# Feed-forward block: the semaphores of `Ffn` declared as explicit attributes

A Trainium2 kernel in raw Bass, reviewed for correctness before it was run.

## The reference

~~~python
import math
import jax, jax.numpy as jnp
from jax import lax
import numpy as np
D_MODEL = 1024
BATCH = 1
SEQ = 1024
DEPTH = 1
MIX_WIDTH = D_MODEL
HEAD_GROUP_DIM = 64
MLA_HEADS = 8
MLA_NOPE_DIM = 64
MLA_ROPE_DIM = 32
MLA_V_DIM = HEAD_GROUP_DIM
MLA_Q_RANK = 256
MLA_KV_RANK = 128
ROPE_THETA = 10000.0
Q_BLOCK = 128
HYENA_CHANNELS = MIX_WIDTH - MLA_HEADS * MLA_V_DIM
HYENA_GROUPS = HYENA_CHANNELS // HEAD_GROUP_DIM
HYENA_ORDER = 2
SHORT_CONV = 3
FILTER_BANDS = 16
FILTER_EMB = 2 * FILTER_BANDS + 1
FILTER_HIDDEN = 64
DECAY_TARGET = 1e-2
FAST_DECAY_PCT = 0.3
SLOW_DECAY_PCT = 1.5
MAX_DECAY = math.log(DECAY_TARGET) / FAST_DECAY_PCT
MIN_DECAY = math.log(DECAY_TARGET) / SLOW_DECAY_PCT
N_GROUPS = MLA_HEADS + HYENA_GROUPS
IN_COLS = MLA_Q_RANK + MLA_KV_RANK + MLA_ROPE_DIM + (HYENA_ORDER + 1) * HYENA_CHANNELS
IN_SPLITS = (MLA_Q_RANK, MLA_Q_RANK + MLA_KV_RANK, MLA_Q_RANK + MLA_KV_RANK + MLA_ROPE_DIM)
FFN_HIDDEN = 2816
FFN_RES = 0.5
EPS = 1e-6
kernel_name = 'hymba_mla_hyena_macaron'
def rmsnorm(x, g):
    xf = x.astype(jnp.float32)
    y = xf * lax.rsqrt(jnp.mean(xf * xf, axis=-1, keepdims=True) + EPS)
    return y.astype(x.dtype) * g
def swiglu(x, w_gate, w_up, w_down):
    return (jax.nn.silu(x @ w_gate) * (x @ w_up)) @ w_down
def rope_tables(seq):
    inv = 1.0 / (ROPE_THETA ** (jnp.arange(0, MLA_ROPE_DIM, 2, dtype=jnp.float32) / MLA_ROPE_DIM))
    ang = jnp.arange(seq, dtype=jnp.float32)[:, None] * inv[None, :]
    return jnp.cos(ang), jnp.sin(ang)
def apply_rope(x, cos, sin):
    half = x.shape[-1] // 2
    x1, x2 = x[..., :half], x[..., half:]
    cos = cos.astype(x.dtype)
    sin = sin.astype(x.dtype)
    return jnp.concatenate([x1 * cos - x2 * sin, x1 * sin + x2 * cos], axis=-1)
def mla(c_q, c_kv, k_rope, q_norm_g, w_uq, kv_norm_g, w_ukv):
    B, S, _ = c_q.shape
    q = (rmsnorm(c_q, q_norm_g) @ w_uq).reshape(B, S, MLA_HEADS, MLA_NOPE_DIM + MLA_ROPE_DIM)
    kv = (rmsnorm(c_kv, kv_norm_g) @ w_ukv).reshape(B, S, MLA_HEADS, MLA_NOPE_DIM + MLA_V_DIM)
    q_nope, q_pe = q[..., :MLA_NOPE_DIM], q[..., MLA_NOPE_DIM:]
    k_nope, v = kv[..., :MLA_NOPE_DIM], kv[..., MLA_NOPE_DIM:]
    cos, sin = rope_tables(S)
    q_pe = apply_rope(q_pe, cos[:, None, :], sin[:, None, :])
    k_pe = apply_rope(k_rope, cos, sin)
    scale = (MLA_NOPE_DIM + MLA_ROPE_DIM) ** -0.5
    q = jnp.concatenate([q_nope, q_pe], axis=-1) * scale
    k = jnp.concatenate([k_nope, jnp.broadcast_to(k_pe[:, :, None, :], (B, S, MLA_HEADS, MLA_ROPE_DIM))], axis=-1)
    n_blk = S // Q_BLOCK
    q_blocks = q.reshape(B, n_blk, Q_BLOCK, MLA_HEADS, q.shape[-1]).transpose(1, 0, 2, 3, 4)
    def attend(qb):
        s = jnp.einsum('bqhd,bkhd->bhqk', qb, k).astype(jnp.float32)
        p = jax.nn.softmax(s, axis=-1).astype(v.dtype)
        return jnp.einsum('bhqk,bkhd->bqhd', p, v)
    out = lax.map(attend, q_blocks)
    return out.transpose(1, 0, 2, 3, 4).reshape(B, S, MLA_HEADS * MLA_V_DIM)
def short_conv(u, w, b):
    S = u.shape[1]
    pad = SHORT_CONV // 2
    up = jnp.pad(u, ((0, 0), (pad, SHORT_CONV - 1 - pad), (0, 0)))
    y = b
    for tap in range(SHORT_CONV):
        y = y + up[:, tap:tap + S] * w[tap]
    return y
def hyena_filters(L, w1, b1, w2, b2, w3, freq):
    f32 = jnp.float32
    pos = jnp.arange(L, dtype=f32)
    t = pos / max(L - 1, 1)
    bands = jnp.linspace(1e-4, FILTER_BANDS - 1, FILTER_BANDS, dtype=f32)
    ang = (2.0 * math.pi * pos / L)[:, None] * bands[None, :]
    z = jnp.concatenate([t[:, None], jnp.cos(ang), -jnp.sin(ang)], axis=-1)
    fr = freq.astype(f32)
    h = jnp.sin(fr * (z @ w1.astype(f32) + b1.astype(f32)))
    h = jnp.sin(fr * (h @ w2.astype(f32) + b2.astype(f32)))
    h = h @ w3.astype(f32)
    deltas = jnp.abs(jnp.linspace(MIN_DECAY, MAX_DECAY, HYENA_CHANNELS, dtype=f32))
    decay = jnp.exp(-t[:, None] * deltas[None, :])
    h = h.reshape(L, HYENA_ORDER, 2, HYENA_CHANNELS) * decay[:, None, None, :]
    h_fwd, h_bwd = h[:, :, 0], h[:, :, 1]
    k = jnp.concatenate([h_fwd, jnp.zeros((1, HYENA_ORDER, HYENA_CHANNELS), f32), h_bwd[:0:-1]], axis=0)
    k = k / jnp.sum(jnp.abs(k), axis=0, keepdims=True)
    return jnp.fft.rfft(k, axis=0)
def fftconv(u, k_f, d):
    L = u.shape[1]
    uf32 = u.astype(jnp.float32)
    u_f = jnp.fft.rfft(uf32, n=2 * L, axis=1)
    y = jnp.fft.irfft(u_f * k_f[None], n=2 * L, axis=1)[:, :L]
    return (y + uf32 * d.astype(jnp.float32)).astype(u.dtype)
def hyena(u, conv_w, conv_b, w1, b1, w2, b2, w3, freq, d_skip):
    L = u.shape[1]
    u = short_conv(u, conv_w, conv_b)
    v, x1, x2 = jnp.split(u, HYENA_ORDER + 1, axis=-1)
    k_f = hyena_filters(L, w1, b1, w2, b2, w3, freq)
    z = fftconv(v, k_f[:, 0], d_skip[0]) * x1
    z = fftconv(z, k_f[:, 1], d_skip[1]) * x2
    return z
def setup_inputs(seed: int = 0) -> dict:
    key = jax.random.key(seed)
    ks = iter(jax.random.split(key, 40))
    def nrm(shape, scale):
        return jax.random.normal(next(ks), shape, jnp.float32) * scale
    def gain(shape):
        return 1.0 + nrm(shape, 0.02)
    L_ = DEPTH
    return {
        'x': nrm((BATCH, SEQ, D_MODEL), 1.0),
        'ffn1_norm_g': gain((L_, D_MODEL)),
        'ffn1_w_gate': nrm((L_, D_MODEL, FFN_HIDDEN), D_MODEL ** -0.5),
        'ffn1_w_up': nrm((L_, D_MODEL, FFN_HIDDEN), D_MODEL ** -0.5),
        'ffn1_w_down': nrm((L_, FFN_HIDDEN, D_MODEL), FFN_HIDDEN ** -0.5),
        'mix_norm_g': gain((L_, D_MODEL)),
        'w_in': nrm((L_, D_MODEL, IN_COLS), D_MODEL ** -0.5),
        'q_norm_g': gain((L_, MLA_Q_RANK)),
        'w_uq': nrm((L_, MLA_Q_RANK, MLA_HEADS * (MLA_NOPE_DIM + MLA_ROPE_DIM)), MLA_Q_RANK ** -0.5),
        'kv_norm_g': gain((L_, MLA_KV_RANK)),
        'w_ukv': nrm((L_, MLA_KV_RANK, MLA_HEADS * (MLA_NOPE_DIM + MLA_V_DIM)), MLA_KV_RANK ** -0.5),
        'hyena_conv_w': nrm((L_, SHORT_CONV, (HYENA_ORDER + 1) * HYENA_CHANNELS), SHORT_CONV ** -0.5),
        'hyena_conv_b': nrm((L_, (HYENA_ORDER + 1) * HYENA_CHANNELS), 0.01),
        'filt_w1': nrm((L_, FILTER_EMB, FILTER_HIDDEN), FILTER_EMB ** -0.5),
        'filt_b1': nrm((L_, FILTER_HIDDEN), 0.01),
        'filt_w2': nrm((L_, FILTER_HIDDEN, FILTER_HIDDEN), FILTER_HIDDEN ** -0.5),
        'filt_b2': nrm((L_, FILTER_HIDDEN), 0.01),
        'filt_w3': nrm((L_, FILTER_HIDDEN, HYENA_ORDER * 2 * HYENA_CHANNELS), FILTER_HIDDEN ** -0.5),
        'filt_freq': gain((L_, FILTER_HIDDEN)),
        'hyena_d': nrm((L_, HYENA_ORDER, HYENA_CHANNELS), 0.1),
        'head_norm_g': gain((L_, MIX_WIDTH)),
        'w_out': nrm((L_, MIX_WIDTH, D_MODEL), MIX_WIDTH ** -0.5),
        'ffn2_norm_g': gain((L_, D_MODEL)),
        'ffn2_w_gate': nrm((L_, D_MODEL, FFN_HIDDEN), D_MODEL ** -0.5),
        'ffn2_w_up': nrm((L_, D_MODEL, FFN_HIDDEN), D_MODEL ** -0.5),
        'ffn2_w_down': nrm((L_, FFN_HIDDEN, D_MODEL), FFN_HIDDEN ** -0.5),
        'final_norm_g': gain((D_MODEL,)),
    }
def reference(x, ffn1_norm_g, ffn1_w_gate, ffn1_w_up, ffn1_w_down, mix_norm_g, w_in,
              q_norm_g, w_uq, kv_norm_g, w_ukv, hyena_conv_w, hyena_conv_b,
              filt_w1, filt_b1, filt_w2, filt_b2, filt_w3, filt_freq, hyena_d,
              head_norm_g, w_out, ffn2_norm_g, ffn2_w_gate, ffn2_w_up, ffn2_w_down,
              final_norm_g):
    B, S, _ = x.shape
    for l in range(DEPTH):
        x = x + FFN_RES * swiglu(rmsnorm(x, ffn1_norm_g[l]), ffn1_w_gate[l], ffn1_w_up[l], ffn1_w_down[l])
        u = rmsnorm(x, mix_norm_g[l]) @ w_in[l]
        c_q, c_kv, k_rope, u_hy = jnp.split(u, IN_SPLITS, axis=-1)
        a = mla(c_q, c_kv, k_rope, q_norm_g[l], w_uq[l], kv_norm_g[l], w_ukv[l])
        h = hyena(u_hy, hyena_conv_w[l], hyena_conv_b[l], filt_w1[l], filt_b1[l],
                  filt_w2[l], filt_b2[l], filt_w3[l], filt_freq[l], hyena_d[l])
        mix = jnp.concatenate([a, h], axis=-1).reshape(B, S, N_GROUPS, HEAD_GROUP_DIM)
        mix = rmsnorm(mix, head_norm_g[l].reshape(N_GROUPS, HEAD_GROUP_DIM)).reshape(B, S, MIX_WIDTH)
        x = x + mix @ w_out[l]
        x = x + FFN_RES * swiglu(rmsnorm(x, ffn2_norm_g[l]), ffn2_w_gate[l], ffn2_w_up[l], ffn2_w_down[l])
    return rmsnorm(x, final_norm_g)
_drawn_inputs = setup_inputs
def setup_inputs(seed=0):
    import zlib
    import numpy as np
    out = dict(_drawn_inputs(seed))
    spreads = {}
    factors = {'ffn1_norm_g': 4.61,
     'q_norm_g': 5.572,
     'kv_norm_g': 2.914,
     'filt_b1': 8.0,
     'filt_b2': 6.018,
     'filt_freq': 6.108,
     'head_norm_g': 18.099,
     'ffn2_norm_g': 8.0,
     'final_norm_g': 7.833,
     'hyena_conv_b': 5.549}
    for name, (base, spread) in spreads.items():
        noise = np.random.default_rng([zlib.crc32(name.encode()), seed]).standard_normal(out[name].shape)
        drawn = base * np.exp(spread * noise) if base else spread * noise
        out[name] = __import__('jax').numpy.asarray(drawn.astype(out[name].dtype))
    for name, factor in factors.items():
        out[name] = (out[name] * factor).astype(out[name].dtype)
    return out
~~~

## The kernel before

This version passed the check below.

Parts that the change does not touch are left out, as marked.

~~~python
import math
from contextlib import ExitStack
import numpy as np
import concourse.bass as bass
import concourse.mybir as mybir
F32 = mybir.dt.float32
F32R = mybir.dt.float32r
ACT = mybir.ActivationFunctionType
ALU = mybir.AluOpType
AXX = mybir.AxisListType.X
P = 128
SEQ = 1024
D = 1024
KT = D // P
TT = SEQ // P
HALF = 512
FFN = 2816
EPS = 1e-6
Q_RANK, KV_RANK, ROPE = 256, 128, 32
HEADS, NOPE, VD = 8, 64, 64
QK = NOPE + ROPE
C = 512
HID = 64
BANDS = 16
EMB = 2 * BANDS + 1
WT = SEQ // 2 // P
GROUPS = 16
IN_COLS = Q_RANK + KV_RANK + ROPE + 3 * C
# ... lines 29 to 71 left out
class Chip:
    def __init__(self, nc, ctx):
# ... lines 74 to 77 left out
        self.ps = ctx.enter_context(nc.psum_tensor("ps", [P, 8 * HALF], F32))
# ... lines 79 to 88 left out
    def sem(self, name):
        self.sems.append(self.nc.alloc_semaphore(name=name))
# ... lines 91 to 108 left out
class FeatureNorm:
    def __init__(self, chip, tag, src, tiles, gain, hi, lo, squares, root, scaled, pair=0):
        self.nc, self.chip, self.src, self.tiles, self.gain = chip.nc, chip, src, tiles, gain
        self.hi, self.lo, self.squares, self.root, self.scaled, self.pair = hi, lo, squares, root, scaled, pair
        self.squared = chip.sem(f"{tag}_squared")
        self.summed = chip.sem(f"{tag}_summed")
        self.rooted = chip.sem(f"{tag}_rooted")
        self.rstd_ready = chip.sem(f"{tag}_rstd_ready")
        self.y_scaled = chip.sem(f"{tag}_y_scaled")
        self.hi_ready = chip.sem(f"{tag}_hi_ready")
        self.lo_ready = chip.sem(f"{tag}_lo_ready")
    def scalar(self, act, src_ready=None):
        nc = self.nc
# ... lines 122 to 160 left out
def filters_block(chip, dram, x_raw, x_loaded):
# ... lines 162 to 179 left out
    h2t = [chip.at(f"f_h2t{s}", 164 + 0.5 * s, [HID, P]) for s in range(2)]
    s = chip.sem
    loaded, w3_loaded, skip_loaded = s("f_loaded"), s("f_w3_loaded"), s("f_skip_loaded")
    linear, step, sine = s("f_linear"), s("f_step"), s("f_sine")
# ... lines 184 to 189 left out
    SPEC_STEPS = 5
    UNITS = 2 * WT
# ... lines 192 to 275 left out
                taps(0, 0)
                taps(1, 1)
                magnitudes(0, 0, True, False)
                with by_two(pe, 2, TT) as i:
                    taps(i, 0)
                    magnitudes(i - 1, 1, False, False)
                    taps(i + 1, 1)
                    magnitudes(i, 0, False, False)
                magnitudes(TT - 1, 1, False, True)
                pe.wait_ge(decayed, TT * (o + 1))
                pe.wait_ge(lo_ready, TT * (o + 1))
                def transform(wt, o=o):
                    for r in range(2):
                        pe.wait_ge(table_loaded[r], 16 * (WT * o + wt + 1))
                        if r == 0:
                            if not isinstance(wt, int):
                                pe.wait_ge(even_copied, WT * o + wt)
                        elif not isinstance(wt, int):
                            pe.wait_ge(spec_step, SPEC_STEPS * (WT * o + wt))
                        for tt in range(TT // 2):
                            for cs in range(2):
                                last = three_pass(nc, [chip.bank(2 * r + cs)], table[r][:, tt, cs, 0, :],
                                                  table[r][:, tt, cs, 1, :], [tap_hi[:, cs, r * (TT // 2) + tt, :]],
                                                  [tap_lo[:, cs, r * (TT // 2) + tt, :]], tt == 0, tt == TT // 2 - 1)
                        last.then_inc(table_used, 1)
                transform(0)
                with pe.Fori(1, WT) as wt:
                    transform(wt)
        @block.scalar
        def _(act):
            for layer in range(2):
                act.wait_ge(step, 7 * (layer + 1))
                nc.scalar.activation((h1, h2)[layer][:, :], arg[:, :], ACT.Sin).then_inc(sine, 1)
            for o in range(2):
                def tap(i, slot, dst, o=o):
                    act.wait_ge(decayed, TT * o + i + 1)
                    if o or not isinstance(i, int) or i >= 2:
                        act.wait_ge(mag_summed, TT * o + i - 1)
                    nc.scalar.activation(mag[slot][:, :], raw[slot][:, :], ACT.Abs).then_inc(mag_ready, 1)
                    act.wait_ge(mixed, 2 * (TT * o + i + 1))
                    nc.scalar.activation(dst, mixd[slot][:, :, :], ACT.Copy).then_inc(hi_ready, 1)
                if o == 1:
                    act.wait_ge(table_used, UNITS)
                tap(0, 0, tap_hi[:, :, 0, :])
                tap(1, 1, tap_hi[:, :, 1, :])
                with by_two(act, 2, TT) as i:
                    tap(i, 0, tap_hi[:, :, ds(i, 1), :].rearrange("p a b c -> p a (b c)"))
                    tap(i + 1, 1, tap_hi[:, :, ds(i + 1, 1), :].rearrange("p a b c -> p a (b c)"))
                def copy_even(wt, o=o):
                    act.wait_ge(table_used, UNITS * o + 2 * wt + 1)
                    if o or not isinstance(wt, int):
                        act.wait_ge(spec_step, SPEC_STEPS * (WT * o + wt))
                    nc.scalar.activation(even[:, :, :], chip.pair(0).rearrange("p (a c) -> p a c", a=2),
                                         ACT.Copy).then_inc(even_copied, 1)
                copy_even(0)
                with act.Fori(1, WT) as wt:
                    copy_even(wt)
        @block.vector
        def _(dve):
            for layer in range(2):
                at = 7 * layer
                dve.wait_ge(linear, layer + 1)
                if layer:
                    dve.wait_ge(sine, 1)
                nc.vector.tensor_scalar(arg[:, :], chip.pair(layer, HID), chip.fcol[:, layer:layer + 1],
                                        chip.fcol[:, 2:3], ALU.add, ALU.mult).then_inc(step, 1)
                dve.wait_ge(step, at + 1)
                nc.vector.tensor_scalar(turn[:, :], arg[:, :], turns, big, ALU.mult, ALU.add).then_inc(step, 1)
                dve.wait_ge(step, at + 2)
                nc.vector.tensor_scalar(turn[:, :], turn[:, :], big, None, ALU.subtract).then_inc(step, 1)
                for k, part in enumerate((c1, c2, c3)):
                    dve.wait_ge(step, at + 3 + k)
                    nc.vector.scalar_tensor_tensor(out=arg[:, :], in0=turn[:, :], scalar=-part, in1=arg[:, :],
                                                   op0=ALU.mult, op1=ALU.add).then_inc(step, 1)
                dve.wait_ge(step, at + 6)
                nc.vector.tensor_scalar(arg[:, :], arg[:, :], -pi, pi, ALU.max, ALU.min).then_inc(step, 1)
            dve.wait_ge(w3_loaded, 32)
            for o in range(2):
                def tap(i, slot, dec, hi, lo, o=o):
                    u = TT * o + i
                    again = bool(o) or not isinstance(i, int)
                    dve.wait_ge(taps_out, u + 1)
                    if again:
                        dve.wait_ge(mag_ready, u - 1)
                        dve.wait_ge(mixed, 2 * (u - 1))
                    nc.vector.tensor_tensor(raw[slot][:, :], chip.pair(slot), dec, ALU.mult).then_inc(decayed, 1)
                    dve.wait_ge(decayed, u + 1)
                    if again:
                        dve.wait_ge(hi_ready, u - 1)
                        dve.wait_ge(lo_ready, u - 1)
                    nc.vector.tensor_tensor(mixd[slot][:, 0, :], raw[slot][:, 0:C], raw[slot][:, C:2 * C],
                                            ALU.add).then_inc(mixed, 1)
                    nc.vector.tensor_tensor(mixd[slot][:, 1, :], raw[slot][:, 0:C], raw[slot][:, C:2 * C],
                                            ALU.subtract).then_inc(mixed, 1)
                    dve.wait_ge(mixed, 2 * (u + 1))
                    dve.wait_ge(hi_ready, u + 1)
                    nc.vector.tensor_tensor(lo, mixd[slot][:, :, :], hi, ALU.subtract).then_inc(lo_ready, 1)
                def tap_at(i, slot):
                    view = [t[:, :, ds(i, 1), :].rearrange("p a b c -> p a (b c)") for t in (tap_hi, tap_lo)]
                    tap(i, slot, decay[:, ds(i, 1), :].rearrange("p a c -> p (a c)"), view[0].bitcast(F32), view[1])
                for i in range(2):
                    tap(i, i, decay[:, i, :], tap_hi[:, :, i, :].bitcast(F32), tap_lo[:, :, i, :])
                with by_two(dve, 2, TT) as i:
                    tap_at(i, 0)
                    tap_at(i + 1, 1)
                dve.wait_ge(mag_summed, TT * (o + 1))
                if o == 1:
                    dve.wait_ge(spec_step, SPEC_STEPS * WT)
                nc.vector.reciprocal(rnorm[:, :], chip.bank(7)).then_inc(rnorm_ready, 1)
                dve.wait_ge(rnorm_ready, o + 1)
                dve.wait_ge(skip_loaded, 16 * (o + 1))
                def spectrum(wt, o=o):
                    u = WT * o + wt
                    at = SPEC_STEPS * u
                    dve.wait_ge(even_copied, u + 1)
                    dve.wait_ge(table_used, UNITS * o + 2 * wt + 2)
                    if o or not isinstance(wt, int):
                        dve.wait_ge(spec_stored, 16 * u)
                        dve.wait_ge(spec_step, at)
                    nc.vector.tensor_tensor(spec[:, 0:2, :], even[:, :, :],
                                            chip.pair(1).rearrange("p (a c) -> p a c", a=2), ALU.add).then_inc(spec_step, 1)
                    nc.vector.tensor_tensor(spec[:, 2, :], even[:, 0, :], chip.bank(2), ALU.subtract).then_inc(spec_step, 1)
                    nc.vector.tensor_tensor(spec[:, 3, :], chip.bank(3), even[:, 1, :], ALU.subtract).then_inc(spec_step, 1)
                    dve.wait_ge(spec_step, at + 3)
                    nc.vector.tensor_tensor(spec[:, :, :], spec[:, :, :],
                                            rnorm[:, :].unsqueeze(1).to_broadcast([P, 4, C]), ALU.mult).then_inc(spec_step, 1)
                    dve.wait_ge(spec_step, at + 4)
                    nc.vector.tensor_tensor(spec[:, 0:3:2, :], spec[:, 0:3:2, :],
                                            skip[:, :].unsqueeze(1).to_broadcast([P, 2, C]), ALU.add).then_inc(spec_step, 1)
                spectrum(0)
                with dve.Fori(1, WT) as wt:
                    spectrum(wt)
def input_block(chip, x_raw, x_loaded, xT, gain, x_hi, x_lo, prefetch):
    nc = chip.nc
    squares, root, scaled = norm_buffers(chip, "n1")
    norm = FeatureNorm(chip, "n1", xT, KT, gain, x_hi, x_lo, squares, root, scaled)
    turned, xT_ready = chip.sem("x_turned"), chip.sem("xT_ready")
    with nc.Block() as block:
        @block.sync
        def _(sp):
            prefetch(sp)
        @block.tensor
        def _(pe):
            pe.wait_ge(x_loaded, 16)
            for k in range(KT):
                if k >= 3:
                    pe.wait_ge(xT_ready, k - 2)
                for i in range(TT):
                    last = nc.tensor.transpose(chip.ps[:, (1 + k % 3) * 2 * HALF + i * P:(1 + k % 3) * 2 * HALF + (i + 1) * P],
                                               x_raw[:, i, k * P:(k + 1) * P], chip.ident[:, :])
                last.then_inc(turned, 1)
            norm.tensor(pe)
        @block.scalar
        def _(act):
            for k in range(KT):
                act.wait_ge(turned, k + 1)
                nc.scalar.activation(xT[:, k, :], chip.pair(1 + k % 3), ACT.Copy).then_inc(xT_ready, 1)
            norm.scalar(act, xT_ready)
        @block.vector
        def _(dve):
            dve.wait_ge(xT_ready, KT)
            norm.vector(dve)
def norm_buffers(chip, tag):
    return (chip.at(f"{tag}_squares", 168, [P, 2, SEQ]), chip.at(f"{tag}_root", 176, [P, SEQ]),
            chip.at(f"{tag}_scaled", 184, [P, 2, SEQ]))
def norm_block(chip, tag, xT, gain, x_hi, x_lo, prefetch, spill=None):
    nc = chip.nc
    squares, root, scaled = norm_buffers(chip, tag)
    norm = FeatureNorm(chip, tag, xT, KT, gain, x_hi, x_lo, squares, root, scaled)
    spilled = chip.sem(f"{tag}_spilled")
    with nc.Block() as block:
        @block.sync
        def _(sp):
            prefetch(sp)
            if spill is not None:
                sp.dma_start(spill, xT[:]).then_inc(spilled, 16)
                sp.wait_ge(spilled, 16)
        @block.tensor
        def _(pe):
            norm.tensor(pe)
        @block.scalar
        def _(act):
            norm.scalar(act)
        @block.vector
        def _(dve):
            norm.vector(dve)
class Ffn:
    STEPS = FFN // (2 * P)
    def __init__(self, chip, tag, w_gate, w_up, w_down, xT, x_hi, x_lo):
        self.chip, self.nc, self.xT, self.x_hi, self.x_lo = chip, chip.nc, xT, x_hi, x_lo
        self.w_in = (w_gate, w_up)
        self.w_down = w_down
        self.wgu = [[[chip.at(f"{tag}_w{m}{s}{hl}", 96 + 16 * s + 8 * m + 4 * hl, [P, KT, P], F32R) for hl in range(2)]
                     for m in range(2)] for s in range(2)]
        self.wd = [chip.at(f"{tag}_wd{hl}", 128 + 8 * hl, [P, 2, D], F32R) for hl in range(2)]
        self.gu_raw = [chip.at(f"{tag}_gu_raw{m}", 144 + 8 * m, [P, KT, 2 * P]) for m in range(2)]
        self.d_raw = chip.at(f"{tag}_d_raw", 160, [P, 2, D])
        self.h = [[chip.at(f"{tag}_h{g}{hl}", 168 + 16 * g + 8 * hl, [P, 2, SEQ], F32R) for hl in range(2)]
                  for g in range(2)]
        self.silu = chip.at(f"{tag}_silu", 200, [P, SEQ])
        for name in ("gu_loaded", "d_loaded", "gu_hi", "gu_ready", "d_hi", "d_ready", "gate_done", "up_done",
                     "silu_done", "h_made", "h_hi", "h_ready", "d_done", "y_added"):
            self.__dict__[name] = chip.sem(f"{tag}_{name}")
    def load_gu(self, sp, g):
        for m in range(2):
            sp.dma_start(self.gu_raw[m][:], self.w_in[m].rearrange("(k p) f -> p k f", p=P)[:, :, ds(g * 2 * P, 2 * P)]
                         ).then_inc(self.gu_loaded, 16)
    def load_d(self, sp, g):
        sp.dma_start(self.d_raw[:], self.w_down[ds(g * 2 * P, 2 * P), :].rearrange("(a p) d -> p a d", p=P)
                     ).then_inc(self.d_loaded, 16)
    def prefetch(self, sp):
        self.load_gu(sp, 0)
        self.load_d(sp, 0)
    def loop(self, eng, step):
        step(0, 0)
        step(1, 1)
        with by_two(eng, 2, self.STEPS - 1) as g:
            step(g, 0)
            step(g + 1, 1)
        step(self.STEPS - 1, 0)
        step(self.STEPS, 1)
    def run(self):
        nc, chip, STEPS = self.nc, self.chip, self.STEPS
        x_hi, x_lo, xT = self.x_hi, self.x_lo, self.xT
        def at_first(g):
            return isinstance(g, int) and g == 0
        def is_tail(g):
            return isinstance(g, int) and g == STEPS
        def has_next(g):
            return not (isinstance(g, int) and g >= STEPS - 1)
        with nc.Block() as block:
            @block.sync
            def _(sp):
                def step(g, slot):
                    if has_next(g):
                        sp.wait_ge(self.gu_ready, 4 * (g + 1))
                        self.load_gu(sp, g + 1)
                        sp.wait_ge(self.d_ready, 2 * (g + 1))
                        self.load_d(sp, g + 1)
                self.loop(sp, step)
            @block.tensor
            def _(pe):
                def gate_up(g, s):
                    n = 2 * g + s
                    for m in range(2):
                        pe.wait_ge(self.gu_ready, 4 * g + 2 * s + m + 1)
                        if not (at_first(g) and s == 0):
                            pe.wait_ge((self.silu_done, self.h_made)[m], n)
                        for k in range(KT):
                            last = three_pass(nc, [chip.bank(2 * m), chip.bank(2 * m + 1)], self.wgu[s][m][0][:, k, :],
                                              self.wgu[s][m][1][:, k, :], halves(x_hi, k), halves(x_lo, k),
                                              k == 0, k == KT - 1)
                        last.then_inc((self.gate_done, self.up_done)[m], 1)
                def down(g, slot, part):
                    h_hi, h_lo = self.h[slot]
                    if part == 0:
                        pe.wait_ge(self.d_ready, 2 * (g + 1))
                        pe.wait_ge(self.h_ready, 2 * (g + 1))
                    for d in range(4 * part, 4 * part + 4):
                        if not (isinstance(g, int) and g == 0 and d < 2):
                            pe.wait_ge(self.y_added, KT * g + d - 1)
                        for a in range(2):
                            last = three_pass(nc, [chip.bank(4 + 2 * (d % 2)), chip.bank(5 + 2 * (d % 2))],
                                              self.wd[0][:, a, d * P:(d + 1) * P], self.wd[1][:, a, d * P:(d + 1) * P],
                                              halves(h_hi, a), halves(h_lo, a), a == 0, a == 1)
                        last.then_inc(self.d_done, 1)
                def step(g, slot):
                    if not is_tail(g):
                        gate_up(g, 0)
                    if not at_first(g):
                        down(g - 1, 1 - slot, 0)
                    if not is_tail(g):
                        gate_up(g, 1)
                    if not at_first(g):
                        down(g - 1, 1 - slot, 1)
                self.loop(pe, step)
            @block.scalar
            def _(act):
                def round_gu(g, s):
                    for m in range(2):
                        if m == 0 and s == 0:
                            act.wait_ge(self.gu_loaded, 32 * (g + 1))
                        if m == 0 and not at_first(g):
                            act.wait_ge(self.up_done, 2 * (g - 1) + s + 1)
                        nc.scalar.activation(self.wgu[s][m][0][:, :, :], self.gu_raw[m][:, :, s * P:(s + 1) * P],
                                             ACT.Copy).then_inc(self.gu_hi, 1)
                def round_d(g):
                    act.wait_ge(self.d_loaded, 16 * (g + 1))
                    if not at_first(g):
                        act.wait_ge(self.d_done, KT * g)
                    for a in range(2):
                        nc.scalar.activation(self.wd[0][:, a, :], self.d_raw[:, a, :], ACT.Copy).then_inc(self.d_hi, 1)
                def hidden(g, s, slot):
                    n = 2 * g + s
                    act.wait_ge(self.gate_done, n + 1)
                    if not (at_first(g) and s == 0):
                        act.wait_ge(self.h_ready, n)
                    nc.scalar.activation(self.silu[:, :], chip.pair(0), ACT.Silu).then_inc(self.silu_done, 1)
                    act.wait_ge(self.h_made, n + 1)
                    if not isinstance(g, int) or g >= 2:
                        act.wait_ge(self.d_done, KT * (g - 1))
                    nc.scalar.activation(self.h[slot][0][:, s, :], self.silu[:, :], ACT.Copy).then_inc(self.h_hi, 1)
                round_gu(0, 0)
                round_gu(0, 1)
                def step(g, slot):
                    if not at_first(g):
                        round_d(g - 1)
                    if is_tail(g):
                        return
                    for s in range(2):
                        hidden(g, s, slot)
                        if has_next(g):
                            round_gu(g + 1, s)
                self.loop(act, step)
            @block.vector
            def _(dve):
                def rest_gu(g, s):
                    for m in range(2):
                        dve.wait_ge(self.gu_hi, 4 * g + 2 * s + m + 1)
                        nc.vector.tensor_tensor(self.wgu[s][m][1][:, :, :], self.gu_raw[m][:, :, s * P:(s + 1) * P],
                                                self.wgu[s][m][0][:, :, :].bitcast(F32), ALU.subtract).then_inc(self.gu_ready, 1)
                def rest_d(g):
                    for a in range(2):
                        dve.wait_ge(self.d_hi, 2 * g + a + 1)
                        nc.vector.tensor_tensor(self.wd[1][:, a, :], self.d_raw[:, a, :], self.wd[0][:, a, :].bitcast(F32),
                                                ALU.subtract).then_inc(self.d_ready, 1)
                def add(g, d):
                    dve.wait_ge(self.d_done, KT * g + d + 1)
                    if not (isinstance(g, int) and g == 0):
                        dve.wait_ge(self.y_added, KT * g + d + 1 - KT)
                    nc.vector.scalar_tensor_tensor(out=xT[:, d, :], in0=chip.pair(2 + d % 2), scalar=0.5,
                                                   in1=xT[:, d, :], op0=ALU.mult, op1=ALU.add).then_inc(self.y_added, 1)
                def make_h(g, s):
                    n = 2 * g + s
                    dve.wait_ge(self.up_done, n + 1)
                    dve.wait_ge(self.silu_done, n + 1)
                    nc.vector.tensor_tensor(self.silu[:, :], self.silu[:, :], chip.pair(1), ALU.mult).then_inc(self.h_made, 1)
                def rest_h(g, s, slot):
                    n = 2 * g + s
                    dve.wait_ge(self.h_made, n + 1)
                    dve.wait_ge(self.h_hi, n + 1)
                    nc.vector.tensor_tensor(self.h[slot][1][:, s, :], self.silu[:, :],
                                            self.h[slot][0][:, s, :].bitcast(F32), ALU.subtract).then_inc(self.h_ready, 1)
                rest_gu(0, 0)
                rest_gu(0, 1)
                def step(g, slot):
                    if not at_first(g):
                        rest_d(g - 1)
                    for s in range(2):
                        if not is_tail(g):
                            make_h(g, s)
                        if not at_first(g):
                            add(g - 1, 4 * s)
                        if not is_tail(g):
                            rest_h(g, s, slot)
                        if not at_first(g):
                            add(g - 1, 4 * s + 1)
                        if has_next(g):
                            rest_gu(g + 1, s)
                        if not at_first(g):
                            add(g - 1, 4 * s + 2)
                            add(g - 1, 4 * s + 3)
                self.loop(dve, step)
class ColumnWeights:
    def __init__(self, chip, tag, weights, raw_kb, split_kb):
        self.chip, self.nc, self.weights = chip, chip.nc, weights
        self.raw = [chip.at(f"{tag}_raw{s}", raw_kb + 4 * s, [P, KT, P]) for s in range(2)]
        self.split = [[chip.at(f"{tag}_split{s}{hl}", split_kb + 8 * s + 4 * hl, [P, KT, P], F32R) for hl in range(2)]
                      for s in range(2)]
        self.loaded = [chip.sem(f"{tag}_loaded{s}") for s in range(2)]
        self.hi, self.ready, self.used = chip.sem(f"{tag}_hi"), chip.sem(f"{tag}_ready"), chip.sem(f"{tag}_used")
    def load(self, sp, n, slot, col, cols=P):
        sp.dma_start(self.raw[slot][:, :, 0:cols],
                     self.weights.rearrange("(k p) c -> p k c", p=P)[:, :, ds(col, cols)]).then_inc(self.loaded[slot], 16)
    def round(self, act, n, slot, cols=P):
        act.wait_ge(self.loaded[slot], 8 * (n - slot) + 16)
        if not isinstance(n, int) or n >= 2:
            act.wait_ge(self.used, n - 1)
        self.nc.scalar.activation(self.split[slot][0][:, :, 0:cols], self.raw[slot][:, :, 0:cols], ACT.Copy).then_inc(self.hi, 1)
    def rest(self, dve, n, slot, cols=P):
        dve.wait_ge(self.hi, n + 1)
        self.nc.vector.tensor_tensor(self.split[slot][1][:, :, 0:cols], self.raw[slot][:, :, 0:cols],
                                     self.split[slot][0][:, :, 0:cols].bitcast(F32), ALU.subtract).then_inc(self.ready, 1)
    def product(self, pe, n, slot, outs, x_hi, x_lo, done, cols=P):
        pe.wait_ge(self.ready, n + 1)
        for k in range(KT):
            last = three_pass(self.nc, outs, self.split[slot][0][:, k, 0:cols], self.split[slot][1][:, k, 0:cols],
                              halves(x_hi, k), halves(x_lo, k), k == 0, k == KT - 1)
        last.then_inc(self.used, 1)
HEAD_TILES = 4
HY_TILES = 3 * C // P
def mixer_in_block(chip, w, x_hi, x_lo, cq, ckv, kr, v_hi, v_lo, gates, conv_w, conv_b):
    nc = chip.nc
    padded = [chip.at(f"m_padded{s}", 168 + 4.25 * s, [P, SEQ + 2]) for s in range(2)]
    conv = [chip.at(f"m_conv{s}", 177 + 4 * s, [P, SEQ]) for s in range(2)]
    s = chip.sem
    evacuated, pads, conv_step = s("m_evacuated"), s("m_pads"), s("m_conv_step")
    turned, v_rounded, settled = s("m_turned"), s("m_v_rounded"), s("m_settled")
    HY0 = HEAD_TILES
    N = HEAD_TILES + HY_TILES
    def col(n):
        return n * P if n < 3 else Q_RANK + KV_RANK
    with nc.Block() as block:
# ... lines 679 to 799 left out
def hyena_block(chip, dram, v_hi, v_lo, gates):
# ... lines 801 to 807 left out
    z = chip.at("y_z", 196, [P, 2, C])
    s = chip.sem
    table_loaded = [s(f"y_table_loaded{k}") for k in range(2)]
    filt_loaded = [s(f"y_filt_loaded{k}") for k in range(2)]
# ... lines 812 to 814 left out
    UNITS = 2 * WT
    STEPS = 12
# ... lines 817 to 975 left out
def attention_block(chip, dram, cq, ckv, kr, attn):
# ... lines 977 to 1001 left out
    kv_norm = FeatureNorm(chip, "akv", ckv, KV_RANK // P, chip.kv_gain, ckv_hi, ckv_lo, squares2, root2, scaled2, 1)
    s = chip.sem
    ropes_loaded, wv_loaded, k_swapped = s("a_ropes_loaded"), s("a_wv_loaded"), s("a_k_swapped")
    w_loaded = [s(f"a_w_loaded{k}") for k in range(2)]
# ... lines 1006 to 1017 left out
    R = slice(NOPE, QK)
    SCALE = QK ** -0.5
# ... lines 1020 to 1363 left out
def mixer_out_block(chip, dram, w, attn, hyena, xT):
# ... lines 1365 to 1372 left out
    power, rstd = chip.o_power, chip.o_rstd
    s = chip.sem
    x_loaded, squared, stat, rooted, normed_ready = (s("o_x_loaded"), s("o_squared"), s("o_stat"), s("o_rooted"),
                                                     s("o_normed_ready"))
    turned, mix_hi_ready, mix_ready, added = s("o_turned"), s("o_mix_hi_ready"), s("o_mix_ready"), s("o_added")
    CT = D // P
    with nc.Block() as block:
# ... lines 1380 to 1431 left out
        def _(dve):
            HT = TT * HEADS
# ... lines 1434 to 1480 left out
def output_block(chip, dram, xT):
# ... lines 1482 to 1485 left out
    total, root = chip.e_total, chip.e_root
    s = chip.sem
    gain_loaded, turned, squared, rooted, scaled = (s("e_gain_loaded"), s("e_turned"), s("e_squared"), s("e_rooted"),
                                                    s("e_scaled"))
# ... lines 1490 to 1530 left out
def encoder(nc, dram):
    with ExitStack() as ctx:
# ... lines 1533 to 1552 left out
        chip.e_root = chip.small("e_root", [P, TT])
        chip.consts_ready = chip.sem("consts_ready")
        columns_loaded, filled = chip.sem("columns_loaded"), chip.sem("filled")
        xT = chip.at("xT", 0, [P, KT, SEQ])
        x_hi = chip.at("x_hi", 32, [P, KT, SEQ], F32R)
        x_lo = chip.at("x_lo", 64, [P, KT, SEQ], F32R)
        x_raw = chip.at("x_raw", 32, [P, TT, D])
        with nc.Block() as block:
# ... lines 1561 to 1569 left out
            def _(sp):
# ... lines 1571 to 1574 left out
                sp.wait_ge(columns_loaded, 16 * 8)
        x_loaded = chip.sem("x_loaded")
        filters_block(chip, dram, x_raw, x_loaded)
        ffn1 = Ffn(chip, "f1", dram["ffn1_w_gate"], dram["ffn1_w_up"], dram["ffn1_w_down"], xT, x_hi, x_lo)
# ... lines 1579 to 1602 left out
INPUTS = ["x", "ffn1_norm_g", "ffn1_w_gate", "ffn1_w_up", "ffn1_w_down", "mix_norm_g", "w_in", "q_norm_g", "w_uq",
# ... lines 1604 to 1606 left out
COLUMNS = ("ffn1_norm_g", "mix_norm_g", "ffn2_norm_g", "q_norm_g", "kv_norm_g", "head_norm_g", "hyena_conv_w",
           "hyena_conv_b", "filt_b1", "filt_b2", "filt_freq")
def kernel(**inputs):
# ... lines 1610 to 1613 left out
    for name in INPUTS:
# ... lines 1615 to 1619 left out
        dram[name] = nc.dram_tensor(f"in_{name}", a.shape, F32, kind="ExternalInput").ap()
    out = nc.dram_tensor("out_y", (SEQ, D), F32, kind="ExternalOutput")
    dram["out"] = out.ap()
    dram["residual"] = nc.dram_tensor("residual", (P, KT * SEQ), F32, kind="Internal").ap()
    dram["spectra"] = nc.dram_tensor("spectra", (2 * WT * P, 4 * C), F32, kind="Internal").ap()
# ... lines 1625 to 1632 left out
~~~

## The change

The constructor of `Ffn` used to create its fourteen semaphores in a loop over names and to store them through `self.__dict__`. The new version names each one as an ordinary attribute, two to a line, so that a reader or an editor can find where `gu_ready` or `d_done` comes from. Producers and consumers that belong together, such as `gate_done` and `up_done`, share a line. The generated program is meant to stay as it was.

~~~diff
--- before.py
+++ after.py
@@ -472,11 +472,15 @@
         self.d_raw = chip.at(f"{tag}_d_raw", 160, [P, 2, D])
         self.h = [[chip.at(f"{tag}_h{g}{hl}", 168 + 16 * g + 8 * hl, [P, 2, SEQ], F32R) for hl in range(2)]
                   for g in range(2)]
         self.silu = chip.at(f"{tag}_silu", 200, [P, SEQ])
-        for name in ("gu_loaded", "d_loaded", "gu_hi", "gu_ready", "d_hi", "d_ready", "gate_done", "up_done",
-                     "silu_done", "h_made", "h_hi", "h_ready", "d_done", "y_added"):
-            self.__dict__[name] = chip.sem(f"{tag}_{name}")
+        self.gu_loaded, self.d_loaded = chip.sem(f"{tag}_gu_loaded"), chip.sem(f"{tag}_d_loaded")
+        self.gu_hi, self.gu_ready = chip.sem(f"{tag}_gu_hi"), chip.sem(f"{tag}_gu_ready")
+        self.d_hi, self.d_ready = chip.sem(f"{tag}_d_hi"), chip.sem(f"{tag}_d_ready")
+        self.gate_done, self.up_done = chip.sem(f"{tag}_gate_done"), chip.sem(f"{tag}_up_done")
+        self.silu_done, self.h_made = chip.sem(f"{tag}_silu_done"), chip.sem(f"{tag}_h_made")
+        self.h_hi, self.h_ready = chip.sem(f"{tag}_h_hi"), chip.sem(f"{tag}_h_ready")
+        self.d_done, self.y_added = chip.sem(f"{tag}_d_done"), chip.sem(f"{tag}_y_added")
     def load_gu(self, sp, g):
         for m in range(2):
             sp.dma_start(self.gu_raw[m][:], self.w_in[m].rearrange("(k p) f -> p k f", p=P)[:, :, ds(g * 2 * P, 2 * P)]
                          ).then_inc(self.gu_loaded, 16)
~~~

## The check

The check is the build for the chip, then a run in the instruction-level simulator with its race detector on. The run must end, and the outputs must be finite and agree with the reference within bounds. The ways it can end:

A. it passes
B. a data race: two accesses to the same memory (SBUF, PSUM or DRAM) that nothing orders, a PSUM bank conflict among them
C. a semaphore race: a wait that different increments can meet, or an increment or clear that is not ordered with a wait and can change what the wait sees
D. deadlock or hang: instructions wait on each other for ever, whether the build finds the cycle, the simulator stops, or the run times out
E. NaN or inf turns up in an output or on the way
F. wrong values: finite, but they differ from the reference by more than the check allows
G. a read of memory that was never written or still holds another tile's data, or an access out of bounds
H. the build refuses the kernel: no space, an operand or instruction that the hardware rules do not allow, or a check of the builder such as low-precision accumulation
I. the chip stops the program with an error

## The review, before the run

The edit touches only the constructor of `Ffn`. No instruction, wait, increment, address or loop bound is rewritten. The risk is therefore in the naming: a semaphore dropped, two attributes bound to one semaphore, a pair swapped in a tuple assignment, a duplicate name, or a changed allocation order.

**Completeness.** The old tuple has fourteen names: `gu_loaded, d_loaded, gu_hi, gu_ready, d_hi, d_ready, gate_done, up_done, silu_done, h_made, h_hi, h_ready, d_done, y_added`. The new code has seven lines of two, and all fourteen are present. Every `self.<name>` semaphore used in `load_gu`, `load_d` and `run` is among them.

**Pairing.** In each line the left attribute matches the first f-string and the right one the second, for example `self.d_hi, self.d_ready = chip.sem(f"{tag}_d_hi"), chip.sem(f"{tag}_d_ready")`. A swap would in any case only change a label, since attributes are used consistently. Each attribute gets its own `chip.sem` call, so none is aliased.

**Order and count.** A right-hand tuple is evaluated left to right, so allocation follows the old order. `chip.sems` receives the same entries in the same places. Any later clearing over that list is unaffected, and the semaphore total does not move.

**Return value.** `chip.sem` was already used for its result (`self.squared = chip.sem(...)`), so direct assignment is sound. Writing to `__dict__` on a plain class equals setting an attribute. `Ffn` shows no slots and no property that would differ, and no attribute set earlier has one of these names (`h` and `silu` are distinct from `h_hi` and `silu_done`).

The protocol below the edit, with `STEPS` = 11:

- `gu_loaded` rises 32 per group, and ACT waits for `32 * (g + 1)`. The next load waits for `gu_ready` at `4 * (g + 1)`, four subtracts per group, so the two DMAs of a group cannot mix with the next group's. `d_loaded` is the same with 16 and `d_ready` at `2 * (g + 1)`.
- `wgu` is rewritten for group g after `up_done >= 2 * (g - 1) + s + 1`. That is the last matmul to read that half in group g-1, since gate runs before up on PE. DVE's low part follows through `gu_hi`.
- `wd` is rewritten after `d_done >= KT * g`, which means all eight down products of the previous group are complete.
- `silu` is overwritten after `h_ready >= n`. DVE's `rest_h` itself waits for `h_hi`, so the ACT copy has also finished.
- `h[slot]` is reused two groups later behind `d_done >= KT * (g - 1)`, which is the end of `down(g - 2)`.
- Gate banks 0-1 wait for `silu_done >= n` and up banks 2-3 for `h_made >= n`. Banks 4-7 alternate by `d % 2` behind `y_added >= KT * g + d - 1`, which is the add two products earlier.
- The loop runs steps 0 and 1, then 2..9 by two, then 10 and the tail 11. `has_next` stops loads and splits at the last group, so the final counts are 44 for `gu_ready`, 22 for `d_ready` and 88 for `d_done` and `y_added`, as before.

Shapes, dtypes, SBUF offsets and numerics are unchanged, so the sums are the same as in the version that passed.

The place that deserves the least trust is the set of seven tuple assignments, where a slip would show as a missing attribute or a shared semaphore. Compared name by name, they hold.

A 97%, B 0.5%, C 0.5%, D 0.5%, E 0.2%, F 0.5%, G 0.2%, H 0.5%, I 0.1%

Forecast: A

## The result

The version passed the check.

## Why

The pass follows from an edit that leaves the traced program alone. Every wait, increment, address and loop bound in `load_gu`, `load_d` and `run` is the same text as in the version that passed before. Only the way fourteen attributes get their semaphores has changed.

**One semaphore per attribute.** The old tuple lists fourteen names, and the seven new lines bind the same fourteen. Each has its own `chip.sem` call. A chained form such as `self.gu_hi = self.gu_ready = chip.sem(...)` would have broken the weight split. DVE waits for `self.gu_hi` at `4 * g + 2 * s + m + 1`. For group 0 and half 0, `m` = 1 waits for 2. With one shared semaphore, ACT's first rounding and DVE's own first subtract would make 2, and DVE could read `self.wgu[0][1][0]` before ACT had written it. PE's wait for `gu_ready` at 1 could also pass on ACT's increment alone (not run).

**No name left out.** A dropped name, say `y_added`, would raise an attribute error when `run` first used it, before any simulation (not run).

**Order inside a line.** In `self.gate_done, self.up_done = chip.sem(f"{tag}_gate_done"), chip.sem(f"{tag}_up_done")` the right side is evaluated left to right. The allocations and the appends to `self.sems` therefore keep their sequence. Crossing the two labels would only rename two distinct semaphores, since both the increments and the waits go through the attributes.

**The tag.** Each label still carries `{tag}`. Losing it in one line could let two `Ffn` objects ask for the same name. What `alloc_semaphore` does then is not shown.

**The protocol beneath still holds.**
- `gu_loaded` takes two DMAs of 16 per group and is waited for only at `32 * (g + 1)`. The next pair is issued after `sp.wait_ge(self.gu_ready, 4 * (g + 1))`, so increments of two groups do not mix.
- `wgu` is rewritten behind `act.wait_ge(self.up_done, 2 * (g - 1) + s + 1)`, the last product that read that half in the previous group.
- `wd` is rewritten behind `act.wait_ge(self.d_done, KT * g)`.
- `h[slot]` is reused behind `act.wait_ge(self.d_done, KT * (g - 1))`, the end of `down(g - 2)`.
- The accumulators alternate behind `pe.wait_ge(self.y_added, KT * g + d - 1)`, which the add two products earlier satisfies.
- With `STEPS` = 11, the loop runs 0, 1, then 2 to 9 by two, then 10 and the tail 11. It ends at 44 for `gu_ready`, 22 for `d_ready` and 88 for `d_done` and `y_added`.

**What is not settled.** The rest of `chip.sem` after its append, the bodies of `by_two` and `three_pass`, and the place where the second feed-forward block is built, are among the lines left out. The instruction streams of the two versions were not compared. That they are identical is inferred from the diff, and the pass agrees with it.

## On a chip

The edit adds no chip risk of its own, since the code shows the same waits and increments as before. A simulator pass leaves the numerics open: the Trainium skill, "ScalarE: Activation LUTs", says activation functions are piecewise cubic fits that are not exact in fp32, and nothing shown says whether the simulator models those fits for `ACT.Silu` and `ACT.Sin`, or the rounding to `F32R` as the chip does it.

## The review in hindsight

The review was right. The deciding step was the name-by-name comparison: fourteen old names against seven lines of two, each with its own `chip.sem` call, in the same allocation order.

It also judged correctly that crossing two labels is harmless while the attributes are used consistently. That narrowed the real dangers to a missing attribute and a shared semaphore.

Its trace of the protocol agrees with the printed code, including the trip sequence 0, 1, 2 to 9, 10, 11 and the final counts. That trace was not needed to settle this edit, but it shows what a shared semaphore would have damaged. The review stopped at naming that danger and did not work out which wait would have passed early.

## What to carry to other kernels

When a loop that creates semaphores by name is written out by hand, compare the two lists name by name, and check that every attribute has its own allocation and that the order and number are kept. A label swapped between two distinct semaphores is only a renaming as far as every increment, wait and clear goes through the attribute or treats all semaphores alike, so check that too, while one semaphore behind two attributes lets increments of one kind meet waits of the other. For DMA semaphores, also check that each wait is for the full count of all transfers of its group on the semaphore (here 32 for the two loads of a group) and that the next group of transfers on it is issued only behind a wait for that full count, this one or another. The Trainium skill, "DMA: Bandwidth & Descriptors", warns that transfers in flight on one semaphore can fill each other's count.
